# A change to a kernel

A Trainium2 kernel in Tile. Each change is traced through the code before it is run; then its result is given, and at the end why.

## The inputs

From the reference program:

~~~python
D_MODEL = 1024
BATCH = 1
SEQ = 1024
DEPTH = 1
SSM_WIDTH = D_MODEL // 2
SSM_GROUP = 16
SSM_GROUPS = SSM_WIDTH // SSM_GROUP
SSM_STATE = 64
SSM_CHUNK_MAX = 512
DT_MIN = 1e-3
DT_MAX = 1e-1
ATTN_HEADS = 8
HEAD_DIM = 64
ATTN_WIDTH = ATTN_HEADS * HEAD_DIM
IDX_HEADS = 8
IDX_DIM = 64
IDX_SCALE = (IDX_HEADS * IDX_DIM) ** -0.5
TOPK_MAX = 256
Q_BLOCK = 128
RMS_EPS = 1e-6
IN_WIDTHS = (
    SSM_WIDTH,
    SSM_WIDTH,
    ATTN_WIDTH,
    HEAD_DIM,
    HEAD_DIM,
    ATTN_WIDTH,
    IDX_HEADS * IDX_DIM,
    IDX_DIM,
    IDX_HEADS,
    D_MODEL,
    D_MODEL,
)
IN_COLS = sum(IN_WIDTHS)
IN_SPLITS = tuple(int(s) for s in np.cumsum(IN_WIDTHS)[:-1])
kernel_name = "hybrid_s5_dsa_gated_parallel"
_drawn_inputs = setup_inputs
def setup_inputs(seed: int = 0) -> dict:
    key = jax.random.key(seed)
    ks = jax.random.split(key, 20)
    f32 = jnp.float32
    G, N, P = SSM_GROUPS, SSM_STATE, SSM_GROUP
    def nrm(k, shape, std):
        return jax.random.normal(k, shape, f32) * std
    n_idx = jnp.arange(N, dtype=f32)
    return {
        "x": nrm(ks[0], (BATCH, SEQ, D_MODEL), 1.0),
        "c": nrm(ks[1], (BATCH, D_MODEL), 1.0),
        "norm_g": 1.0 + nrm(ks[2], (DEPTH, D_MODEL), 0.02),
        "w_mod": nrm(ks[3], (DEPTH, D_MODEL, 3 * D_MODEL), 0.5 * D_MODEL ** -0.5),
        "b_mod": nrm(ks[4], (DEPTH, 3 * D_MODEL), 0.01),
        "w_in": nrm(ks[5], (DEPTH, D_MODEL, IN_COLS), D_MODEL ** -0.5),
        "a_re": -0.5 + nrm(ks[6], (DEPTH, G, N), 0.01),
        "a_im": math.pi * n_idx + nrm(ks[7], (DEPTH, G, N), 0.01),
        "b_re": nrm(ks[8], (DEPTH, G, N, P), (2 * P) ** -0.5),
        "b_im": nrm(ks[9], (DEPTH, G, N, P), (2 * P) ** -0.5),
        "c_re": nrm(ks[10], (DEPTH, G, P, N), N ** -0.5),
        "c_im": nrm(ks[11], (DEPTH, G, P, N), N ** -0.5),
        "d_skip": nrm(ks[12], (DEPTH, SSM_WIDTH), 1.0),
        "log_dt": jax.random.uniform(ks[13], (DEPTH, G), f32,
                                     minval=math.log(DT_MIN), maxval=math.log(DT_MAX)),
        "w_glu": nrm(ks[14], (DEPTH, SSM_WIDTH, 2 * SSM_WIDTH), SSM_WIDTH ** -0.5),
        "b_glu": nrm(ks[15], (DEPTH, 2 * SSM_WIDTH), 0.01),
        "w_a_o": nrm(ks[16], (DEPTH, SSM_WIDTH, D_MODEL), SSM_WIDTH ** -0.5),
        "w_b_o": nrm(ks[17], (DEPTH, ATTN_WIDTH, D_MODEL), ATTN_WIDTH ** -0.5),
        "w_out": nrm(ks[18], (DEPTH, D_MODEL, D_MODEL), D_MODEL ** -0.5),
        "final_g": 1.0 + nrm(ks[19], (D_MODEL,), 0.02),
    }
def setup_inputs(seed=0):
    import zlib
    import numpy as np
    out = dict(_drawn_inputs(seed))
    spreads = {}
    factors = {'norm_g': 8.0,
     'b_mod': 8.0,
     'a_re': 64.0,
     'a_im': 64.0,
     'b_re': 64.0,
     'b_im': 64.0,
     'c_re': 64.0,
     'c_im': 64.0,
     'log_dt': 64.0,
     'b_glu': 58.521,
     'final_g': 7.936}
    for name, (base, spread) in spreads.items():
        noise = np.random.default_rng([zlib.crc32(name.encode()), seed]).standard_normal(out[name].shape)
        drawn = base * np.exp(spread * noise) if base else spread * noise
        out[name] = __import__('jax').numpy.asarray(drawn.astype(out[name].dtype))
    for name, factor in factors.items():
        out[name] = (out[name] * factor).astype(out[name].dtype)
    return out
~~~

## The kernel

This version passes the check below. Parts that the changes do not touch are left out, as marked.

~~~python
import math
from contextlib import ExitStack
import concourse.bass as bass
import concourse.tile as tile
from concourse import mybir
from concourse.masks import make_identity
from concourse._compat import with_exitstack
F32 = mybir.dt.float32
F32R = mybir.dt.float32r
BF = mybir.dt.bfloat16
I32 = mybir.dt.int32
AF = mybir.ActivationFunctionType
OP = mybir.AluOpType
AX = mybir.AxisListType
PSUM = bass.MemoryType.PSUM
DRAM = bass.MemoryType.DRAM
D = 1024
L = 1024
NT = L // 128
ND = D // 128
IDX_SCALE = 512.0 ** -0.5
TOPK = 256
EPS = 1e-6
NEG = -3.0e38
XA, ZA, Q, K, V, ZB, QI, KI, WI, GA, GB = (
    0, 512, 1024, 1536, 1600, 1664, 2176, 2688, 2752, 2760, 3784)
@with_exitstack
def tile_hybrid(ctx, tc, x, c, norm_g, w_mod, b_mod, w_in, a_re, a_im, b_re, b_im,
                c_re, c_im, d_skip, log_dt, w_glu, b_glu, w_a_o, w_b_o, w_out,
                final_g, out):
    nc = tc.nc
    x, norm_g, w_mod, b_mod, w_in = x[0], norm_g[0], w_mod[0], b_mod[0], w_in[0]
    a_re, a_im, b_re, b_im, c_re, c_im = (t[0] for t in (a_re, a_im, b_re, b_im, c_re, c_im))
    d_skip, log_dt, w_glu, b_glu = d_skip[0], log_dt[0], w_glu[0], b_glu[0]
    w_a_o, w_b_o, w_out, out = w_a_o[0], w_b_o[0], w_out[0], out[0]
    def f32(ap):
        return ap.bitcast(F32)
    const = ctx.enter_context(tc.tile_pool(name="const", bufs=1))
    wpool = ctx.enter_context(tc.tile_pool(name="wpool", bufs=2))
    stage = ctx.enter_context(tc.tile_pool(name="stage", bufs=3))
    hpool = ctx.enter_context(tc.tile_pool(name="hpool", bufs=1))
    psd = ctx.enter_context(tc.tile_pool(name="psd", bufs=2, space=PSUM))
    ps_a = ctx.enter_context(ExitStack())
    ps1 = ps_a.enter_context(tc.tile_pool(name="ps1", bufs=5, space=PSUM))
    spill = ctx.enter_context(tc.tile_pool(name="spill", bufs=1, space=DRAM))
    def bank(name):
        return ps1.tile([128, 512], F32, name=name, tag="b1")
    dense = [0, 3]
    def dense_bank(name):
        dense[0] += 1
        if dense[0] % dense[1] == 2:
            return ps1.tile([128, 512], F32, name=name, tag="d3", bufs=1)
        return psd.tile([128, 512], F32, name=name, tag="d")
    ident = const.tile([128, 128], F32, name="ident")
    make_identity(nc, ident)
    ones = const.tile([128, 1], F32, name="ones")
    nc.gpsimd.memset(ones, 1.0)
    def staged(name, dtype=F32, shape=(128, L)):
        return stage.tile(list(shape), dtype, name=name, tag="sg")
    def split(src, hi, lo, hi_eng=None, lo_eng=None):
        (hi_eng or nc.scalar.copy)(hi, src)
        (lo_eng or nc.vector).tensor_sub(lo, src, f32(hi))
    def order(later, earlier):
        tc.add_manual_dep(later.ins, earlier.ins.name, mybir.DependencyInfo(
            mybir.DependencyClass.NoSync, mybir.DependencyReason.DATA), reason="order")
    def rstd_of(t, n=1):
        a, b, y, r = (t[:, i * n:(i + 1) * n] for i in range(4))
        nc.vector.tensor_scalar(a, a, 1.0 / D, EPS, op0=OP.mult, op1=OP.add)
        nc.scalar.sqrt(b, a)
        nc.vector.reciprocal(y, b)
        if n == 1:
            nc.vector.scalar_tensor_tensor(b, y, a, y, op0=OP.mult, op1=OP.mult)
        else:
            nc.vector.tensor_mul(b, y, y)
            nc.vector.tensor_mul(b, b, a)
        nc.vector.tensor_scalar(b, b, -0.5, 1.5, op0=OP.mult, op1=OP.add)
        nc.vector.tensor_mul(r, y, b)
        return r
    first = []
    def behind(inst):
        if first:
            order(inst, first[-1])
    def load_w(src, c0, ncols, nkt, name, early=True, rows=None):
        with tc.high_priority() if early else ExitStack():
            raw = wpool.tile([128, nkt, ncols], F32, name=name + "_w", tag="wraw")
            cols_ = src[:, c0:c0 + ncols]
            if rows:
                for kt in range(nkt):
# ... lines 89 to 92 left out
            hi = wpool.tile([128, nkt, ncols], F32R, name=name + "_wh", tag="whi")
            lo = wpool.tile([128, nkt, ncols], F32R, name=name + "_wl", tag="wlo")
# ... lines 95 to 98 left out
    def pace(lead, number):
        Pace.lead, Pace.number, Pace.done = lead, number, 0
    def paced(inst):
        if Pace.done < Pace.number:
            after = Pace.lead[Pace.done * len(Pace.lead) // Pace.number]
            order(inst, after)
            Pace.done += 1
    def three(ps, wh, wl, rh, rl, first, last):
        paced(nc.tensor.matmul(ps, wh, rh, start=first, stop=False))
        paced(nc.tensor.matmul(ps, wh, rl, start=False, stop=False))
        mm = nc.tensor.matmul(ps, wl, rh, start=False, stop=last)
        paced(mm)
        return mm
    def parts(n, name):
        return ([hpool.tile([128, L], F32R, name=f"{name}_{e}{k}", tag=f"h_{e}{k}") for k in range(n)]
                for e in ("hi", "lo"))
    def project(src, c0, m, rh, rl, nkt, name, early=True, pieces=(0, 1), rows=None):
        wh, wl = load_w(src, c0, m, nkt, name, early, rows)
        for j in pieces:
            sl = slice(512 * j, 512 * j + 512)
            ps = dense_bank(f"{name}_ps")
            for kt in range(nkt):
                three(ps[:m], wh[:, kt], wl[:, kt], rh[kt][:, sl], rl[kt][:, sl],
                      kt == 0, kt == nkt - 1)
            yield ps[:m], sl
    T = 8
    yds = []
    qd = spill.tile([8, 128, L], F32, name="qd")
    kd = spill.tile([2, 128, L], F32, name="kd")
    vd = spill.tile([64, L], F32, name="vd")
    zad = spill.tile([4, 128, L], F32, name="zad")
    zbd = spill.tile([4, 128, L], F32, name="zbd")
    gad = spill.tile([ND, 128, L], F32, name="gad")
    gated = spill.tile([1, D], F32, name="gated")
    gbd = spill.tile([ND, 128, L], F32, name="gbd")
    s5 = ctx.enter_context(ExitStack())
    p2 = s5.enter_context(tc.tile_pool(name="p2a", bufs=1))
    with ExitStack() as st:
        p0 = st.enter_context(tc.tile_pool(name="p0", bufs=2))
        rows = p0.tile([32, 128], F32, name="rows", bufs=1)
        x_sb, wm, wq = [], [], []
        def load_x(t):
            x_sb.append(p0.tile([128, D], F32, name=f"x_sb{t}", tag="x_sb", bufs=8))
            nc.sync.dma_start(x_sb[t], x[128 * t:128 * t + 128])
        def load_mod(dt):
            wq.append(p0.tile([128, 384], F32, name=f"wq{dt}", tag="wq", bufs=3))
            nc.sync.dma_start(wq[dt], w_in[128 * dt:128 * dt + 128, QI:QI + 384])
            wm.append(p0.tile([128, ND, 2, 128], F32, name=f"wm{dt}", tag="wm", bufs=3))
            for s in range(2):
                dma = nc.sync.dma_start(wm[dt][:, :, s], w_mod[:, 1024 * s + 128 * dt:1024 * s + 128 * dt + 128].rearrange(
                    "(kt p) m -> p kt m", p=128))
            return dma
# ... lines 151 to 164 left out
        cols = const.tile([128, 32], F32, name="cols")
        nc.vector.tensor_copy(cols, ps[:, :32])
        sc = const.tile([128, 8], F32, name="sc")
        tanh = nc.scalar.activation(sc, cols[:, 0:8], AF.Tanh, scale=0.5)
        nc.vector.scalar_tensor_tensor(sc, sc, 1.0, cols[:, 0:8], op0=OP.add, op1=OP.mult)
        nc.vector.tensor_scalar_mul(sc, sc, 0.5)
        root = const.tile([128, 1], F32, name="root")
        order(nc.scalar.sqrt(root, ones), tanh)
        xT = [staged(f"xT{k}") if k < 2 else hpool.tile([128, L], F32, name=f"xT{k}", tag=f"h_lo{k}")
              for k in range(ND)]
        def turn(half):
            for t2 in range(4 * half, 4 * half + 4, 2):
                stat = p0.tile([128, 8], F32, name=f"st{t2}", tag="st", bufs=4)
                for t in (t2, t2 + 1):
                    junk = p0.tile([128, D], BF, name=f"junk{t}", tag="junk", bufs=1)
                    nc.scalar.activation(junk, x_sb[t], AF.Square, accum_out=stat[:, t - t2:t - t2 + 1])
                rstd = rstd_of(stat, 2)
                for t in (t2, t2 + 1):
# ... lines 183 to 194 left out
        def summed(dt):
            acc = p0.tile([128, 2, 128], F32, name=f"acc{dt}", tag="acc", bufs=2)
            ac2 = p0.tile([128, 2, 2, 128], F32, name=f"ac2{dt}", tag="ac2", bufs=2)
            ac3 = p0.tile([128, 2, 128], F32, name=f"ac3{dt}", tag="ac3", bufs=2)
# ... lines 199 to 202 left out
            for kt in (5, 6):
                nc.gpsimd.tensor_mul(ac2[:, kt - 5], wm[dt][:, kt],
                                     sc[:, kt:kt + 1, None].to_broadcast([128, 2, 128]))
            nc.scalar.activation(ac3, wm[dt][:, 7], AF.Copy, scale=sc[:, 7:8])
            nc.gpsimd.tensor_add(ac2[:, 0], ac2[:, 0], ac2[:, 1])
            nc.gpsimd.tensor_add(ac2[:, 0], ac2[:, 0], ac3)
# ... lines 209 to 211 left out
        def modulation(dt):
            wqh[dt], wql[dt] = (p0.tile([128, 384], F32R, name=f"wq{e}{dt}", tag=f"wq{e}", bufs=3) for e in "hl")
            split(wq[dt], wqh[dt], wql[dt], lo_eng=nc.gpsimd)
            summed(dt)
            ab[dt] = t = p0.tile([128, 2], F32, name=f"ab{dt}", tag="ab", bufs=3)
            nc.vector.tensor_add(t, mp[:, 2 * dt:2 * dt + 2], cols[:, 16 + dt:32:8])
            nc.vector.scalar_tensor_tensor(t[:, 1:2], t[:, 1:2], 1.0, cols[:, 8 + dt:9 + dt],
                                           op0=OP.add, op1=OP.mult)
# ... lines 220 to 224 left out
        for dt in range(ND):
            if dt and dt + 1 < ND:
                modulation(dt + 1)
            hf = p0.tile([128, L], F32, name=f"hf{dt}", tag="hf", bufs=2)
            scale, bias = ab[dt][:, 1:2], ab[dt][:, 0:1]
            for sl in [slice(512 * j, 512 * j + 512) for j in range(2)] if dt < 2 else [slice(0, L)]:
                nc.scalar.activation(h_hi[dt][:, sl], xT[dt][:, sl], AF.Identity, scale=scale, bias=bias)
                nc.scalar.activation(hf[:, sl], xT[dt][:, sl], AF.Identity, scale=scale, bias=bias)
                last_lo = nc.vector.tensor_sub(h_lo[dt][:, sl], hf[:, sl], f32(h_hi[dt][:, sl]))
                for m in range(3):
# ... lines 235 to 240 left out
    bipool = att.enter_context(tc.tile_pool(name="bipool", bufs=1, side="right"))
    search = ctx.enter_context(ExitStack())
    scpool = search.enter_context(tc.tile_pool(name="scpool", bufs=1, side="right"))
    def halved(pss):
        return [(ps, slice(512 * j, 512 * j + 512)) for j, ps in enumerate(pss)]
    def hi_lo(parts, name, n=128):
        hi, lo = staged(name + "_th", F32R), staged(name + "_tl", F32R)
        for ps, sl in parts:
            split(ps[:n], hi[:n, sl], lo[:n, sl])
        return f32(hi), f32(lo)
    def stack_q(parts, dst_a, dst_b, name):
        hi, lo = hi_lo(parts, name)
        nc.scalar.dma_start(f32(dst_a[0:64]), hi[0:64])
        nc.scalar.dma_start(f32(dst_a[64:128]), lo[0:64])
        nc.scalar.dma_start(f32(dst_b[0:64]), lo[64:128])
        nc.scalar.dma_start(f32(dst_b[64:128]), hi[64:128])
    def stack_k(parts, dst_h, dst_l, name):
        hi, lo = hi_lo(parts, name, 64)
        for o in (0, 64):
            nc.scalar.dma_start(f32(dst_h[o:o + 64]), hi[0:64])
            nc.scalar.dma_start(f32(dst_l[o:o + 64]), lo[0:64])
    def chunks(w):
        n = w if w <= 512 else w // 2
        return [(o, n) for o in range(0, w, n)]
    groups = ((7, 5, 3), (6, 4, 2))
    score, bias = {}, {}
    for i in range(NT):
        w = 128 * (i + 1)
        bias[i] = bipool.tile([128, w], BF, name=f"bias{i}")
        if i >= 2:
            score[i] = scpool.tile([128, w], F32, name=f"score{i}")
    least, most = (scpool.tile([128, 6], F32, name=n) for n in ("least", "most"))
    leads = []
    with ExitStack() as st:
        p1 = st.enter_context(tc.tile_pool(name="p1", bufs=1, reuse_waits="tile"))
        qs = p1.tile([128, 8, L], F32R, name="qi_s")
        ks = p1.tile([128, 2, L], F32R, name="ki_s")
        for m in range(3):
            stack_q(halved(qps[m]), qs[:, 2 * m], qs[:, 2 * m + 1], f"qi{m}")
        def small(name):
            return p2.tile([128, 48], F32, name=name)
        par = {}
        for nm, src in (("ar", a_re), ("ai", a_im)):
            rw = p1.tile([48, 128], F32, name=nm + "_rows", bufs=1)
# ... lines 285 to 297 left out
        sg, nsg = (p2.tile([128, 1], F32, name=n) for n in ("sg", "nsg"))
# ... lines 299 to 301 left out
        MAGIC = 12582912.0
        th, mag, n_ = small("th"), small("mag"), small("n_")
        e0, e1, ei = small("e0"), small("e1"), p2.tile([128, 48], I32, name="ei")
        def exp_(v):
            start = nc.vector.tensor_scalar(e0, v, 88.0, -87.0, op0=OP.min, op1=OP.max)
            nc.vector.tensor_scalar(n_, e0, 1.0 / math.log(2.0), MAGIC, op0=OP.mult, op1=OP.add)
            nc.vector.tensor_scalar(n_, n_, MAGIC, None, op0=OP.subtract)
            for cw in (0.693359375, -2.12194440e-4):
                nc.vector.scalar_tensor_tensor(e0, n_, -cw, e0, op0=OP.mult, op1=OP.add)
            nc.vector.tensor_scalar(ei, n_, 127.0, 8388608.0, op0=OP.add, op1=OP.mult)
            nc.vector.tensor_scalar_mul(e1, e0, 1.0 / 5040)
            for k in range(6, 0, -1):
                nc.vector.scalar_tensor_tensor(e1, e1, 1.0 / math.factorial(k), e0,
                                               op0=OP.add, op1=OP.mult)
            nc.vector.tensor_scalar(v, v, -87.0, None, op0=OP.is_ge)
            nc.vector.tensor_mul(v, v, f32(ei))
            nc.vector.scalar_tensor_tensor(v, e1, 1.0, v, op0=OP.add, op1=OP.mult)
# ... lines 319 to 323 left out
        nc.vector.tensor_scalar(n_, th, 1.0 / (2 * math.pi), MAGIC, op0=OP.mult, op1=OP.add)
        nc.vector.tensor_scalar(n_, n_, MAGIC, None, op0=OP.subtract)
        for cw in (6.28125, 0.0019350051879882812, 3.019916050e-07):
            nc.vector.scalar_tensor_tensor(th, n_, -cw, th, op0=OP.mult, op1=OP.add)
        nc.vector.tensor_scalar(th, th, 3.1415925, -3.1415925, op0=OP.min, op1=OP.max)
        sn, cs = small("sn"), small("cs")
        nc.scalar.activation(sn, th, AF.Sin)
        nc.scalar.activation(cs, th, AF.Sin, scale=0.5)
        nc.vector.tensor_mul(cs, cs, cs)
        nc.vector.tensor_scalar(cs, cs, -2.0, 1.0, op0=OP.mult, op1=OP.add)
# ... lines 334 to 346 left out
        nc.vector.scalar_tensor_tensor(t1, abr, -1.0, ai, op0=OP.add, op1=OP.mult)
        nc.vector.tensor_sub(cid, cid, t1)
        nc.vector.tensor_mul(cid, cid, den)
        nc.vector.tensor_scalar_mul(cid, cid, sg)
        pr, pi = (p2.tile([128, 32, 9], F32, name=n) for n in ("pr", "pi"))
        nc.vector.memset(pr[:, :, 0], 1.0)
        nc.vector.memset(pi[:, :, 0], 0.0)
        nc.vector.tensor_copy(pr[:, :, 1], abr[:, 0:32])
        nc.vector.tensor_copy(pi[:, :, 1], abi[:, 0:32])
        for k in (1, 2, 4):
            s_, d_ = slice(1, k + 1), slice(k + 1, 2 * k + 1)
            ur, ui = (p1.tile([128, 32, k], F32, name=f"{n}{k}", tag=n, bufs=1) for n in ("ur", "ui"))
            kr = pr[:, :, k:k + 1].to_broadcast([128, 32, k])
            ki = pi[:, :, k:k + 1].to_broadcast([128, 32, k])
            nc.vector.tensor_mul(ur, pi[:, :, s_], ki)
            nc.vector.tensor_mul(ui, pi[:, :, s_], kr)
            nc.vector.tensor_mul(pr[:, :, d_], pr[:, :, s_], kr)
            nc.vector.tensor_mul(pi[:, :, d_], pr[:, :, s_], ki)
            nc.vector.tensor_sub(pr[:, :, d_], pr[:, :, d_], ur)
            nc.vector.tensor_add(pi[:, :, d_], pi[:, :, d_], ui)
        prr, pir = (p2.tile([128, 32, 8], F32, name=n) for n in ("prr", "pir"))
        for s in range(T):
            nc.gpsimd.tensor_copy(prr[:, :, s], pr[:, :, 7 - s])
            nc.vector.tensor_scalar_mul(pir[:, :, s], pi[:, :, 7 - s], sg)
        wi = staged("wi")
        def with_wi(parts):
            for ps, sl in parts:
                yield ps, sl
                nc.scalar.copy(wi[64:72, sl], ps[64:72])
        stack_k(with_wi(project(w_in, KI, 72, h_hi, h_lo, ND, "ki", early=False)),
                ks[:, 0], ks[:, 1], "ki")
        stack_q(project(w_in, QI + 384, 128, h_hi, h_lo, ND, "qi3", early=False),
                qs[:, 6], qs[:, 7], "qi3")
        gsum = p1.tile([128, D], F32, name="gsum")
        for m in range(2 * ND):
            sl, kt = slice(512 * (m % 2), 512 * (m % 2) + 512), m // 2
            t = p1.tile([128, 512], F32, name=f"wg{m}", tag="wg", bufs=2)
            nc.sync.dma_start(t, w_mod[128 * kt:128 * kt + 128, 2048:3072][:, sl])
            b = sc[:, kt:kt + 1].to_broadcast([128, 512])
            if kt == 0:
                nc.gpsimd.tensor_mul(gsum[:, sl], t, b)
            else:
                nc.gpsimd.tensor_mul(t, t, b)
                nc.gpsimd.tensor_add(gsum[:, sl], gsum[:, sl], t)
        ps = bank("wi_ps")
        for i in range(2, NT):
            nc.tensor.transpose(ps[:, 8 * i:8 * i + 8], wi[64:72, 128 * i:128 * i + 128],
                                ident[64:72, 64:72])
        wi_t = p1.tile([128, NT, 8], F32, name="wi_t")
        nc.vector.tensor_copy(wi_t[:, 2:].rearrange("p i h -> p (i h)"), ps[:, 16:64])
        for i in groups[0] + groups[1]:
            w = 128 * (i + 1)
            for h in range(8):
                for o, n in chunks(w):
                    ps = bank(f"s{i}_{h}_{o}")
                    for e in range(2):
                        mm = nc.tensor.matmul(ps[:, :n], qs[:, h, 128 * i:128 * i + 128],
                                              ks[:, e, o:o + n], start=e == 0, stop=e == 1)
                    leads.append(mm)
                    r = p1.tile([128, 512], F32, name=f"r{i}_{h}_{o}", tag="r", bufs=3)
                    nc.scalar.activation(r[:, :n], ps[:, :n], AF.Relu, scale=IDX_SCALE)
                    dst = score[i][:, o:o + n]
                    if h == 0:
                        nc.vector.tensor_scalar_mul(dst, r[:, :n], wi_t[:, i, 0:1])
                    else:
                        nc.vector.scalar_tensor_tensor(dst, r[:, :n], wi_t[:, i, h:h + 1], dst,
                                                       op0=OP.mult, op1=OP.add)
            nc.vector.tensor_reduce(least[:, i - 2:i - 1], score[i], axis=AX.X, op=OP.min)
            nc.vector.tensor_reduce(most[:, i - 2:i - 1], score[i], axis=AX.X, op=OP.max)
            nc.gpsimd.affine_select(score[i][:, 128 * i:], score[i][:, 128 * i:],
                                    pattern=[[-1, 128]], compare_op=OP.is_ge, fill=NEG,
                                    base=0, channel_multiplier=1)
        for j in range(2):
            ps = bank(f"gate{j}")
            nc.tensor.matmul(ps[0:1], ones, gsum[:, 512 * j:512 * j + 512], start=True, stop=True)
            b = p1.tile([128, 512], F32, name=f"bgate{j}", tag="wg", bufs=2)[0:1]
            sl = slice(512 * j, 512 * j + 512)
            nc.sync.dma_start(b, b_mod[2048:3072].rearrange("(o d) -> o d", o=1)[:, sl])
            nc.vector.tensor_add(b, b, ps[0:1])
            nc.scalar.activation(b, b, AF.Copy, scale=0.25)
            nc.scalar.dma_start(gated[:, sl], b)
    pace(leads, 120)
    uds = []
    for m in range(4):
        xs = staged(f"xs{m}", F32, (128, T, 128))
        for ps, sl in project(w_in, XA + 128 * m, 128, h_hi, h_lo, ND, f"xa{m}", early=m > 1):
            nc.scalar.copy(xs[:, :, sl.start // T:sl.stop // T], ps.rearrange("p (c s) -> p s c", s=T))
        ud = spill.tile([8, 16, T, 128], F32, name=f"ud{m}")
        nc.scalar.dma_start(ud.rearrange("g p s c -> (g p) s c"), xs)
        uds.append(ud)
    p2a = p2
    p2 = s5.enter_context(tc.tile_pool(name="p2b", bufs=1, reuse_waits="tile"))
    def tmp(shape, name):
        return p2.tile(shape, F32, name=name, tag="tmp", bufs=3)
    def prep(shape, name):
        return p2.tile(shape, F32, name=name, tag="prep", bufs=2)
    bx, by, cx, cy = (p2a.tile([128, 32, 16], F32, name=n) for n in ("bx", "by", "cx", "cy"))
    b_s, b_w = tmp([128, 32, 16], "b_s"), tmp([128, 32, 16], "b_w")
    for o, (e0, e1) in ((0, (b_re, b_im)), (64, (b_im, b_re))):
        nc.scalar.dma_start(b_s[o:o + 64], e0.rearrange("g n p -> n g p"))
        nc.scalar.dma_start(b_w[o:o + 64], e1.rearrange("g n p -> n g p"))
    cb = crd[:, 0:32].rearrange("p (g o) -> p g o", o=1).to_broadcast([128, 32, 16])
    ib = cid[:, 0:32].rearrange("p (g o) -> p g o", o=1).to_broadcast([128, 32, 16])
    u, v = prep([128, 32, 16], "bu"), prep([128, 32, 16], "bv")
    nc.gpsimd.tensor_mul(bx, b_s, cb)
    nc.gpsimd.tensor_mul(u, b_w, ib)
    nc.gpsimd.tensor_add(bx, bx, u)
    nc.gpsimd.tensor_mul(by, b_w, cb)
    nc.gpsimd.tensor_mul(v, b_s, ib)
    nc.gpsimd.tensor_sub(by, by, v)
    for dst, e0, e1, nm in ((cx, c_re, c_im, "cxr"), (cy, c_im, c_re, "cyr")):
        rw = tmp([128, 4, 128], nm)
        for o, e in ((0, e0), (64, e1)):
            nc.scalar.dma_start(rw[:, :, o:o + 64], e.rearrange("(k g) p n -> (g p) k n", k=4))
        ps = bank(nm + "_ps")
        for k in range(4):
            nc.tensor.transpose(ps[:, 128 * k:128 * k + 128], rw[:, k], ident)
        flat = dst.rearrange("p g q -> p (g q)")
        nc.scalar.activation(flat, ps, AF.Copy, scale=nsg if dst is cx else -1.0)
    rw = p2a.tile([32, 16], F32, name="dsk_r")
    nc.scalar.dma_start(rw, d_skip.rearrange("(g p) -> g p", p=16))
    ps = bank("dsk_ps")
    nc.tensor.transpose(ps[:16, :32], rw, ident[:32, :32])
    dsk = p2a.tile([16, 32], F32, name="dsk")
    nc.vector.tensor_copy(dsk, ps[:16, :32])
    pm = mag[:, 32:48]
    wrot = p2.tile([128, 7, 2, 16], F32, name="wrot")
    def square(dr, di, r, i, name):
        u = tmp([128, 16], name)
        nc.vector.tensor_mul(u, i, i)
        nc.vector.scalar_tensor_tensor(di, r, 2.0, i, op0=OP.mult, op1=OP.mult)
        nc.vector.tensor_mul(dr, r, r)
        nc.vector.tensor_sub(dr, dr, u)
# ... lines 480 to 487 left out
    def rotation(j0):
        ct, st_ = (p2.tile([128, 8, 128], F32, name=f"{n}{j0}", tag=n) for n in ("ct", "sn_t"))
# ... lines 490 to 505 left out
    mks = [p2.tile([128, 4, T, 16], F32, name=f"mk{e}") for e in range(2)]
    for mk in mks:
        nc.gpsimd.memset(mk, 0.0)
    for m in range(4):
        u_sb = p2.tile([128, 8, 128], F32, name=f"u{m}", tag="u", bufs=2)
        nc.scalar.dma_start(u_sb, uds[m].rearrange("g p s c -> (p s) g c"))
        yd = spill.tile([T, 16, 8, 128], F32, name=f"yd{m}")
        for half in range(2):
# ... lines 514 to 517 left out
            def bk(ap):
                return ap[:, gs, None].to_broadcast([128, 4, 16, T])
            def bp(ap):
                return ap[:, gs, :, None].to_broadcast([128, 4, 16, T])
            nc.gpsimd.tensor_mul(mt, bk(prr), bp(bx))
            nc.gpsimd.tensor_mul(mu, bk(pir), bp(by))
            nc.gpsimd.tensor_add(mt, mt, mu)
            en = p2.tile([128, 4, 9, 16], F32, name=f"en{q}", tag="en", bufs=2)
            eu = prep([128, 4, T, 16], f"eu{q}")
            bt = lambda ap: ap[:, gs, 1:9, None].to_broadcast([128, 4, T, 16])
            bq = lambda ap: ap[:, gs, None].to_broadcast([128, 4, T, 16])
            nc.gpsimd.tensor_copy(en[:, :, 0], cx[:, gs])
            nc.gpsimd.tensor_mul(en[:, :, 1:9], bt(pr), bq(cx))
# ... lines 531 to 536 left out
            mi = p2.tile([128, 4, 128], F32, name=f"mi{q}", tag="mi", bufs=1)
# ... lines 538 to 543 left out
            ks_ = p2.tile([16, 4, T, 16], F32, name=f"k{q}", tag="kk", bufs=1)
            nc.scalar.copy(ks_.rearrange("p g t q -> p (g t q)"), ps[:16])
            dg = p2.tile([16, 4, 16], F32, name=f"dg{q}", tag="dg", bufs=1)
# ... lines 547 to 557 left out
            sp = p2.tile([128, 2, 2, 128], F32, name=f"sp{q}", tag="sp", bufs=2)
# ... lines 559 to 564 left out
            jr = slice(2 * (q % 4), 2 * (q % 4) + 2)
            cj, sj = ct[:, jr], sn_t[:, jr]
            cj2 = cj.rearrange("p (o j) c -> p o j c", o=1).to_broadcast([128, 2, 2, 128])
            sj2 = sj.rearrange("p (o j) c -> p o j c", o=1).to_broadcast([128, 2, 2, 128])
            d0 = p2.tile([128, 2, 2, 128], F32, name=f"d0{q}", tag="d0", bufs=1)
# ... lines 570 to 585 left out
            hs = p2.tile([128, 4, 128], F32, name=f"hs{q}", tag="hs", bufs=1)
# ... lines 587 to 591 left out
            ps = bank(f"y{q}_ps")
            for g in range(4):
                o = ps[:, 128 * g:128 * g + 128]
                nc.tensor.matmul(o, mk[:, g].rearrange("p t q -> p (t q)"), us[:, g],
                                 start=True, stop=False)
                nc.tensor.matmul(o, en[:, g, 1:9].rearrange("p t q -> p (t q)"), hs[:, g],
                                 start=False, stop=True)
            yg = p2.tile([128, 4, 128], F32, name=f"yg{q}", tag="yg", bufs=1)
            nc.scalar.activation(yg.rearrange("p g c -> p (g c)"), ps, AF.Gelu_apprx_tanh)
            nc.scalar.dma_start(yd[:, :, 4 * half:4 * half + 4].rearrange("t p g c -> (t p) g c"), yg)
        yds.append(yd)
    pace([], 0)
    rows2 = const.tile([8, 128], F32, name="rows2")
    nc.scalar.dma_start(rows2, b_glu.rearrange("(r d) -> r d", d=128))
    ps = bank("rows2_ps")
    nc.tensor.transpose(ps[:, :8], rows2, ident[:8, :8])
    bg = const.tile([128, 8], F32, name="bg")
    nc.vector.tensor_copy(bg, ps[:, :8])
    nc.vector.tensor_scalar_mul(bg[:, 4:8], bg[:, 4:8], 0.5)
    for m in range(4):
        stack_q(project(w_in, Q + 128 * m, 128, h_hi, h_lo, ND, f"q{m}"), qd[2 * m], qd[2 * m + 1], f"q{m}")
    t = staged("vraw")
    def with_v(parts):
        for ps, sl in parts:
            nc.scalar.copy(t[64:128, sl], ps[64:128])
            yield ps, sl
    stack_k(with_v(project(w_in, K, 128, h_hi, h_lo, ND, "kv")), kd[0], kd[1], "k")
    nc.scalar.dma_start(vd, t[64:128])
    def gates(c0, ms, dst, silu, name):
        for m in ms:
            t = staged(f"{name}s{m}")
            for ps, sl in project(w_in, c0 + 128 * m, 128, h_hi, h_lo, ND, f"{name}{m}"):
                nc.scalar.activation(t[:, sl], ps, AF.Tanh, scale=0.5)
                if silu:
                    nc.vector.scalar_tensor_tensor(t[:, sl], t[:, sl], 1.0, ps, op0=OP.add, op1=OP.mult)
            nc.scalar.dma_start(dst[m], t)
    gates(GA, range(ND), gad, False, "ga")
    gates(GB, range(2), gbd, False, "gb")
    gates(ZB, range(3), zbd, True, "zb")
    dense[:] = 0, 1
    gates(ZB, (3,), zbd, True, "zb")
    s5.close()
    for i in range(2):
        nc.gpsimd.memset(bias[i], 0.0)
        nc.gpsimd.affine_select(bias[i][:, 128 * i:], bias[i][:, 128 * i:],
                                pattern=[[-1, 128]], compare_op=OP.is_ge, fill=NEG,
                                base=0, channel_multiplier=1)
    sepool = search.enter_context(tc.tile_pool(name="sepool", bufs=1, side="right"))
    def scr(name, dtype=F32, n=6):
        return sepool.tile([128, n], dtype, name=name)
    def count(src, at, op, dst, name, dtype=BF):
        w = src.shape[1]
        j = sepool.tile([128, L], dtype, name=name, tag="cj" if dtype == BF else "cf", bufs=2)[:, :w]
        nc.vector.tensor_scalar(j, src, at, None, op0=op, op1=OP.add, accum_out=dst)
        return j
    STEPS = 12
    half = scr("half", n=STEPS + 2)
    for n in range(STEPS + 2):
        nc.gpsimd.memset(half[:, n:n + 1], 0.5 ** n)
    below, ranks = scr("below", n=1), scr("ranks", n=8)
    nc.gpsimd.memset(below, 0.5 - TOPK)
    for n in range(8):
        nc.gpsimd.memset(ranks[:, n:n + 1], float(TOPK - 1 - n))
    cge, cgt, at = scr("cge"), scr("cgt"), scr("at")
    best = sepool.tile([128, 6, 8], F32, name="best")
    step = sepool.tile([128, 6, STEPS + 2], F32, name="step")
    nc.vector.tensor_sub(most, most, least)
    nc.vector.tensor_mul(step, most[:, :, None].to_broadcast([128, 6, STEPS + 2]),
                         half[:, None].to_broadcast([128, 6, STEPS + 2]))
    mids, sides = ([[sepool.tile([128, 3], F32, name=f"{n}{g}", tag=f"{n}{g}", bufs=2)
                     for _ in range(STEPS + 1)] for g in range(2)] for n in ("mid", "side"))
    for g, tiles in enumerate(groups):
        for n, i in enumerate(tiles):
            nc.scalar.activation(mids[g][0][:, n:n + 1], least[:, i - 2:i - 1], AF.Identity,
                                 bias=step[:, i - 2, 1:2])
    for b in range(STEPS):
        for g, tiles in enumerate(groups):
            cnt = sepool.tile([128, 3], F32, name=f"cnt{g}_{b}", tag=f"cnt{g}", bufs=2)
            for n, i in enumerate(tiles):
                count(score[i], mids[g][b][:, n:n + 1], OP.is_gt, cnt[:, n:n + 1], f"cj{i}_{b}")
            nc.scalar.activation(sides[g][b], cnt, AF.Sign, bias=below)
            for n, i in enumerate(tiles):
                nc.scalar.activation(mids[g][b + 1][:, n:n + 1], sides[g][b][:, n:n + 1], AF.Identity,
                                     scale=step[:, i - 2, b + 2:b + 3], bias=mids[g][b][:, n:n + 1])
    for g, tiles in enumerate(groups):
        for n, i in enumerate(tiles):
            e = slice(i - 2, i - 1)
            nc.scalar.activation(sides[g][STEPS][:, n:n + 1], mids[g][STEPS][:, n:n + 1], AF.Identity,
                                 bias=step[:, i - 2, STEPS + 1:])
            w = 128 * (i + 1)
            j = count(score[i], sides[g][STEPS][:, n:n + 1], OP.is_gt, cgt[:, e], f"cj{i}_h", F32)
            nc.vector.scalar_tensor_tensor(j, j, NEG, score[i], op0=OP.mult, op1=OP.add)
            nc.vector.max(best[:, i - 2], j)
            nc.vector.scalar_tensor_tensor(best[:, i - 2], ranks, cgt[:, e], best[:, i - 2],
                                           op0=OP.is_equal, op1=OP.mult, accum_out=at[:, e])
            j = count(score[i], at[:, e], OP.is_ge, cge[:, e], f"cj{i}_g")
            nc.scalar.activation(bias[i], j, AF.Copy, scale=-NEG, bias=NEG)
    good = scr("good", n=6)
    sound = scr("sound", n=1)
    nc.vector.tensor_scalar(good, cge, float(TOPK), None, op0=OP.is_equal, op1=OP.add, accum_out=sound)
    flag = bank("flag_ps")
    nc.tensor.matmul(flag[0:1, 0:1], sound, ones, start=True, stop=True)
    rows_ok = scr("rows_ok", I32, 1)
    nc.vector.tensor_copy(rows_ok[0:1], flag[0:1, 0:1])
    found = nc.vector.value_load(rows_ok[0:1, 0:1])
    with tc.If(found < 6 * 128):
        bits = scr("bits", I32, 31)
        for b in range(31):
            nc.vector.memset(bits[:, b:b + 1], 1 << b)
        thr, d, cnt, need = scr("thr", I32), scr("d", I32), scr("cntb"), scr("need")
        for i in score:
            count(score[i], 0.0, OP.is_ge, cnt[:, i - 2:i - 1], f"cj{i}_s")
        nc.vector.tensor_scalar(thr, cnt, TOPK - 0.5, -1.0, op0=OP.is_lt, op1=OP.mult)
        nc.vector.tensor_tensor(thr, thr, bits[:, 30:31].to_broadcast([128, 6]), op=OP.bitwise_xor)
        for b in range(30, -1, -1):
            for i in score:
                e = slice(i - 2, i - 1)
                count(score[i], f32(thr[:, e]), OP.is_ge, cnt[:, e], f"cj{i}_b{b}")
            nc.vector.tensor_scalar(d, cnt, TOPK - 0.5, float(1 << b), op0=OP.is_lt, op1=OP.mult)
            nc.vector.tensor_tensor(thr, d, thr, op=OP.bitwise_xor)
            if b:
                nc.vector.tensor_tensor(thr, thr, bits[:, b - 1:b].to_broadcast([128, 6]), op=OP.bitwise_xor)
        for i in score:
            e, w = slice(i - 2, i - 1), 128 * (i + 1)
            tv = f32(thr[:, e])
            count(score[i], tv, OP.is_gt, cnt[:, e], f"cj{i}_t")
            nc.vector.tensor_scalar(need[:, e], cnt[:, e], -1.0, float(TOPK), op0=OP.mult, op1=OP.add)
            eq = sepool.tile([128, L], BF, name=f"eq{i}", tag="cj", bufs=2)[:, :w]
            cum = sepool.tile([128, L], F32, name=f"cum{i}", tag="cf", bufs=2)[:, :w]
            nc.vector.tensor_scalar(eq, score[i], tv, None, op0=OP.is_equal)
            nc.vector.tensor_tensor_scan(cum, eq, eq, 0.0, op0=OP.add, op1=OP.bypass)
            nc.vector.scalar_tensor_tensor(cum, cum, need[:, e], eq, op0=OP.is_le, op1=OP.mult)
            nc.vector.scalar_tensor_tensor(cum, score[i], tv, cum, op0=OP.is_gt, op1=OP.add)
            nc.vector.tensor_scalar(bias[i], cum, -NEG, NEG, op0=OP.mult, op1=OP.add)
    search.close()
    ps_a.close()
    bpool = ctx.enter_context(tc.tile_pool(name="bpool", bufs=1, reuse_waits="tile"))
    kpool = att.enter_context(tc.tile_pool(name="kpool", bufs=1, side="right", reuse_waits="tile"))
    b_hi = bpool.tile([128, 4, L], F32R, name="b_hi", tag="bh")
    b_lo = bpool.tile([128, 4, L], F32R, name="b_lo", tag="bl")
    leads = []
    with ExitStack() as st:
        p5 = st.enter_context(tc.tile_pool(name="p5", bufs=2, reuse_waits="tile"))
        psl, pst, psv = (st.enter_context(tc.tile_pool(name=n, bufs=2, space=PSUM))
                         for n in ("psl", "pst", "psv"))
        ks = kpool.tile([128, 2, L], F32R, name="k_s")
        nc.sync.dma_start(f32(ks), kd.rearrange("e p n -> p e n"))
        vs = kpool.tile([128, NT, 128], F32R, name="v_s")
        vt = p5.tile([128, L], F32, name="vt", tag="S", bufs=8)
        nc.sync.dma_start(vt[0:64], vd)
        ps = psl.tile([128, 512], F32, name="v_ps", tag="l")
        for j in range(NT):
            nc.tensor.transpose(ps[:, 64 * j:64 * j + 64], vt[0:64, 128 * j:128 * j + 128],
                                ident[:64, :64])
        pv = ps.rearrange("p (j d) -> p j d", j=NT)
        split(pv, vs[:, :, 0:64], vs[:, :, 64:128])
        qts, szs, Ss = {}, {}, {}
        def probs(i, g):
            w = 128 * (i + 1)
            if g == 0:
                qts[i] = p5.tile([128, 8, 128], F32R, name=f"qt{i}", tag="qt")
                nc.sync.dma_start(f32(qts[i]), qd[:, :, 128 * i:128 * i + 128].rearrange("h p n -> p h n"))
            qt = qts[i]
            for e2 in range(2):
                stt = p5.tile([128, 5, 2], F32, name=f"stt{i}_{g}_{e2}", tag="stt", bufs=4)
                mx, mx2, nm, sm, rc = (stt[:, e] for e in range(5))
                for j in range(2):
                    S = p5.tile([128, L], F32, name=f"S{i}_{g}_{e2}{j}", tag="S", bufs=8)
                    Ss[i, g, 2 * e2 + j] = S
                    for ci, (o, n) in enumerate(chunks(w)):
                        ps = psl.tile([128, 512], F32, name=f"l{i}_{g}_{e2}_{j}_{o}", tag="l")
# ... lines 763 to 766 left out
                        nc.vector.tensor_tensor_reduce(
                            out=S[:, o:o + n], in0=ps[:, :n], in1=bias[i][:, o:o + n],
                            scale=1.0, scalar=NEG, op0=OP.add, op1=OP.max,
                            accum_out=(mx, mx2)[ci][:, j:j + 1])
                        if not (e2 and j and o + n == w):
                            yield
# ... lines 773 to 776 left out
                for j in range(2):
                    nc.scalar.activation(S2[j], S2[j], AF.Exp, scale=0.125,
                                         bias=nm[:, j:j + 1], accum_out=sm[:, j:j + 1])
                nc.vector.reciprocal(rc, sm)
                for j in range(2):
                    nc.vector.tensor_scalar_mul(S2[j], S2[j], rc[:, j:j + 1])
            yield
        def turned(i, g, kb):
            ps = pst.tile([128, 512], F32, name=f"pt{i}_{g}_{kb}", tag="pt")
            for j in range(4):
                mm = nc.tensor.transpose(ps[:, 128 * j:128 * j + 128],
                                         Ss[i, g, j][:, 128 * kb:128 * kb + 128], ident)
            leads.extend([mm] * (4, 4, 3, 2, 2, 2, 2, 2)[i])
            ph = p5.tile([128, 512], F32R, name=f"ph{i}_{g}_{kb}", tag="ph")
            pl = p5.tile([128, 512], F32R, name=f"pl{i}_{g}_{kb}", tag="pl")
            split(ps, ph, pl)
            return ph, pl
        pvs = {}
        def weighted(i, g, kb, ph, pl):
            tok = slice(128 * i, 128 * i + 128)
            if kb == 0:
                pvs[i, g] = psv.tile([128, 512], F32, name=f"pv{i}_{g}", tag="pv")
                if g == 0:
                    szs[i] = p5.tile([128, 4, 128], F32, name=f"szb{i}", tag="szb", bufs=1)
# ... lines 801 to 805 left out
            if kb == i:
                a, b = slice(64 * g, 64 * g + 64), slice(64 - 64 * g, 128 - 64 * g)
                t = p5.tile([128, 4, 128], F32, name=f"pvt{i}_{g}", tag="pvt", bufs=1)
# ... lines 809 to 814 left out
        for _ in probs(*steps[0]):
            pass
        held = None
        for n, (i, g) in enumerate(steps):
            nxt = list(steps[n + 1:n + 2])
# ... lines 820 to 822 left out
            for kb in range(i + 1):
                new = (i, g, kb, *turned(i, g, kb))
                while done < n_l * min(1.0, 1.6 * (kb + 1) / (i + 1)):
                    next(gen, None)
                    done += 1
                if held:
# ... lines 829 to 843 left out
        for m in range(4):
# ... lines 845 to 848 left out
            for ps, sl in project(w_glu, 512 + 128 * m, 128, y_hi, y_lo, 4, f"glb{m}", rows="(g p)"):
                nc.scalar.activation(sb[:, sl], ps, AF.Tanh, scale=0.5, bias=bg[:, 4 + m:5 + m])
                nc.vector.scalar_tensor_tensor(z[:, sl], sb[:, sl], 1.0, z[:, sl], op0=OP.add, op1=OP.mult)
            for ps, sl in project(w_glu, 128 * m, 128, y_hi, y_lo, 4, f"gla{m}", rows="(g p)"):
                nc.vector.scalar_tensor_tensor(z[:, sl], ps, bg[:, m:m + 1], z[:, sl], op0=OP.add, op1=OP.mult)
                split(z[:, sl], z_hi[m][:, sl], z_lo[m][:, sl])
        def slot(name, tag, dtype=F32R):
            return hpool.tile([128, L], dtype, name=name, tag=tag)
# ... lines 857 to 868 left out
        def merge(m, pieces):
            g = staged(f"gm{m}_{pieces[0]}")
            o = slice(512 * pieces[0], 512 * pieces[-1] + 512)
            nc.sync.dma_start(g[:, o], gbd[m][:, o])
            for ps, sl in project(w_b_o, 128 * m, 128, bh, bl, 4, f"bo{m}", pieces=pieces):
                nc.vector.scalar_tensor_tensor(g[:, sl], g[:, sl], 1.0, ps, op0=OP.add, op1=OP.mult)
                nc.vector.scalar_tensor_tensor(g[:, sl], m1[m][:, sl], 0.5, g[:, sl],
                                               op0=OP.mult, op1=OP.add)
                split(g[:, sl], m_hi[m][:, sl], m_lo[m][:, sl])
# ... lines 878 to 881 left out
    p7 = ctx.enter_context(tc.tile_pool(name="p7", bufs=1, reuse_waits="tile"))
    gate = p7.tile([128, D], F32, name="gate")
# ... lines 884 to 886 left out
    for k, (m, pieces) in enumerate(steps):
        if m == 4:
            m_hi[m], m_lo[m] = (p7.tile([128, L], F32R, name=f"m_{e}{m}") for e in ("hi", "lo"))
# ... lines 890 to 892 left out
        wo_h[k], wo_l[k] = (p7.tile([128, D], F32R, name=f"wo_{e}{k}") if k < 7 else slot(f"wo_{e}{k}", M1[n])
                            for e, n in (("h", 3), ("l", 7)))
        t = wpool.tile([128, D], F32, name=f"wo{k}", tag="wraw")
# ... lines 896 to 898 left out
    pso = ctx.enter_context(tc.tile_pool(name="pso", bufs=6, space=PSUM))
    fg = bpool.tile([128, D], F32, name="fg", tag="bl")
    nc.sync.dma_start(fg, final_g.rearrange("(o d) -> o d", o=1).to_broadcast([128, D]))
    xy = bpool.tile([128, 4, D], F32, name="xy", tag="bh")
    for t in range(NT):
# ... lines 904 to 906 left out
        stat = const.tile([128, 8], F32, name=f"fs{t}", tag="fs", bufs=2)
        pieces = [(0, 512), (512, 512)] if t < NT - 1 else [(0, 512), (512, 256), (768, 256)]
        for n, (o, w) in enumerate(pieces):
            sl = slice(o, o + w)
            ps = pso.tile([128, 512], F32, name=f"o{t}_ps", tag="o")
# ... lines 912 to 915 left out
            nc.vector.tensor_add(y[:, sl], y[:, sl], xr[:, sl])
            nc.scalar.activation(xr[:, sl], y[:, sl], AF.Square, accum_out=stat[:, 4 + n:5 + n])
        nc.vector.tensor_add(stat[:, 0:1], stat[:, 4:5], stat[:, 5:6])
        if t < NT - 1:
# ... lines 920 to 922 left out
        else:
# ... lines 924 to 926 left out
            rstd = rstd_of(stat)
            nc.scalar.activation(y[:, a], y[:, a], AF.Copy, scale=rstd)
            nc.scalar.dma_start(out[tok, a], y[:, a])
            nc.vector.scalar_tensor_tensor(y[:, b], y[:, b], rstd, fg[:, b], op0=OP.mult, op1=OP.mult)
            nc.sync.dma_start(out[tok, b], y[:, b])
_INS = ["x", "c", "norm_g", "w_mod", "b_mod", "w_in", "a_re", "a_im", "b_re", "b_im", "c_re",
        "c_im", "d_skip", "log_dt", "w_glu", "b_glu", "w_a_o", "w_b_o", "w_out", "final_g"]
_OUTS = [((1, 1024, 1024), "float32")]
def kernel(**inputs):
# ... lines 936 to 942 left out
    for name in _INS:
        a = _np.ascontiguousarray(inputs[name])
        arrays[f"in_{name}_dram"] = a
        args.append(nc.dram_tensor(f"in_{name}_dram", a.shape, _mybir.dt.from_np(a.dtype),
                                   kind="ExternalInput").ap())
    for i, (shape, dtype) in enumerate(_OUTS):
        dt = _mybir.dt.from_np(_np.dtype(dtype))
        args.append(nc.dram_tensor(f"out_{i}_dram", shape, dt, kind="ExternalOutput").ap())
# ... lines 951 to 955 left out
~~~

## The check

Each version is built for the chip and then run in the instruction-level simulator with its race detector on. The run must end, and the outputs must be finite and agree with the reference within bounds. A version can fail by a data race, a semaphore race, a deadlock, NaN or inf, wrong values, a read of memory that it has not written, or a refusal by the build. The simulator fills memory that was never written with NaN and refuses most reads of bytes that still belong to an earlier tile. Tile gives a tile its slot at its first write; tiles of one tag take their slots in the order in which the code first writes them, while other ready work may be reordered; a deadlock over slots is found when the kernel is built. The race detector takes semaphore waits and drains, with what follows from them, as order. Queue order serves between TensorE's matmuls and transposes, except in the row-tile case below; on another engine it does not order a compute instruction's write after an earlier compute instruction's read, whatever the distance. It also counts as data races, when nothing orders them, two engines on one PSUM bank and 32-partition quadrant, reads included; two matmuls from different row tiles of one tiling mode into one bank and quadrant; and two Pool instructions in which different Q7 cores both read or both write the same 16 partitions, the cores being counted from each operand's start partition. A wait on an engine's compute instruction covers its earlier compute instructions. Most reads of SBUF or PSUM bytes last written under another tensor's name are refused, padding included.

## Change 1, to the kernel above

~~~diff
--- before.py
+++ after.py
@@ -407,7 +407,7 @@
                     nc.scalar.activation(r[:, :n], ps[:, :n], AF.Relu, scale=IDX_SCALE)
                     dst = score[i][:, o:o + n]
                     if h == 0:
-                        nc.vector.tensor_scalar_mul(dst, r[:, :n], wi_t[:, i, 0:1])
+                        nc.vector.tensor_scalar(dst, r[:, :n], wi_t[:, i, 0:1], 0.0, op0=OP.mult, op1=OP.add)
                     else:
                         nc.vector.scalar_tensor_tensor(dst, r[:, :n], wi_t[:, i, h:h + 1], dst,
                                                        op0=OP.mult, op1=OP.add)
@@ -652,8 +652,8 @@
     nc.gpsimd.memset(below, 0.5 - TOPK)
     for n in range(8):
         nc.gpsimd.memset(ranks[:, n:n + 1], float(TOPK - 1 - n))
-    cge, cgt, at = scr("cge"), scr("cgt"), scr("at")
-    best = sepool.tile([128, 6, 8], F32, name="best")
+    cgt = scr("cgt")
+    best = sepool.tile([128, 12, 8], F32, name="best")
     step = sepool.tile([128, 6, STEPS + 2], F32, name="step")
     nc.vector.tensor_sub(most, most, least)
     nc.vector.tensor_mul(step, most[:, :, None].to_broadcast([128, 6, STEPS + 2]),
@@ -679,16 +679,20 @@
             nc.scalar.activation(sides[g][STEPS][:, n:n + 1], mids[g][STEPS][:, n:n + 1], AF.Identity,
                                  bias=step[:, i - 2, STEPS + 1:])
             w = 128 * (i + 1)
-            j = count(score[i], sides[g][STEPS][:, n:n + 1], OP.is_gt, cgt[:, e], f"cj{i}_h", F32)
-            nc.vector.scalar_tensor_tensor(j, j, NEG, score[i], op0=OP.mult, op1=OP.add)
-            nc.vector.max(best[:, i - 2], j)
-            nc.vector.scalar_tensor_tensor(best[:, i - 2], ranks, cgt[:, e], best[:, i - 2],
-                                           op0=OP.is_equal, op1=OP.mult, accum_out=at[:, e])
-            j = count(score[i], at[:, e], OP.is_ge, cge[:, e], f"cj{i}_g")
-            nc.scalar.activation(bias[i], j, AF.Copy, scale=-NEG, bias=NEG)
+            g_ = count(score[i], sides[g][STEPS][:, n:n + 1], OP.is_gt, cgt[:, e], f"cj{i}_h")
+            j = sepool.tile([128, L], F32, name=f"j{i}", tag="cf", bufs=2)[:, :w]
+            top, out_ = best[:, 2 * i - 4], best[:, 2 * i - 3]
+            nc.vector.scalar_tensor_tensor(j, g_, NEG, score[i], op0=OP.mult, op1=OP.add)
+            nc.vector.max(top, j)
+            nc.vector.tensor_scalar(out_, ranks, cgt[:, e], NEG, op0=OP.is_lt, op1=OP.mult)
+            nc.vector.tensor_add(top, top, out_)
+            nc.vector.match_replace(j, top, j, -NEG)
+            nc.vector.scalar_tensor_tensor(g_, j, -0.5 * NEG, g_, op0=OP.is_ge, op1=OP.max)
+            nc.scalar.activation(bias[i], g_, AF.Copy, scale=-NEG, bias=NEG)
     good = scr("good", n=6)
     sound = scr("sound", n=1)
-    nc.vector.tensor_scalar(good, cge, float(TOPK), None, op0=OP.is_equal, op1=OP.add, accum_out=sound)
+    nc.vector.tensor_scalar(good, cgt, TOPK - 0.5, None, op0=OP.is_lt)
+    nc.vector.scalar_tensor_tensor(good, cgt, TOPK - 8.5, good, op0=OP.is_gt, op1=OP.mult, accum_out=sound)
     flag = bank("flag_ps")
     nc.tensor.matmul(flag[0:1, 0:1], sound, ones, start=True, stop=True)
     rows_ok = scr("rows_ok", I32, 1)
~~~

### Trace

1. Diff in order.
   - Hunk 1: the h == 0 write of `score[i]` becomes `tensor_scalar` with mult by `wi_t[:, i, 0:1]`, then add 0.0. Same buffers.
   - Hunk 2: `cge` and `at` go; `cgt` stays; `best` grows from [128, 6, 8] to [128, 12, 8].
   - Hunk 3, selection: the count writes a BF tile `g_` (tag "cj", 2 slots). `j` is an F32 tile (tag "cf", 2 slots). `top` and `out_` are rows 2i-4 and 2i-3 of `best`. New are `tensor_add(top, top, out_)`, `match_replace` and an in-place update of `g_`; `bias[i]` is written from `g_`.
   - Hunk 3, flag: `good` comes from two comparisons on `cgt`; `sound` is accumulated in the second.

2. Hunk 1: the operands are SBUF F32, a [128, 1] pointer scalar and an immediate, the form that `nc.vector.tensor_scalar(b, b, -0.5, 1.5, ...)` already uses. A zero from Relu times a negative weight was -0.0; adding 0.0 makes it +0.0. Later heads add r*w to that, and +0.0 + -0.0 is +0.0. No score value moves, and equal zeros now have one bit pattern.

3. Are removed names still read? `cge` fed only `good`, and `at` only the removed count; both reads are gone. The `tc.If` block uses `thr, d, cnt, need, bits`. Nothing dangles.

4. Indices of `best`: i = 2 gives rows 0 and 1, i = 4 gives 4 and 5, i = 7 gives 10 and 11, inside 12. Each `top` is first written by `nc.vector.max`, each `out_` by `tensor_scalar`, before being read. The space change is +192 bytes for `best` less two small tiles, too little to sum.

5. Slots. The loop order is i = 7, 5, 3, 6, 4, 2. Each trip takes one "cj" slot for `g_` and one "cf" slot for `j`. Trip 3 reuses trip 1's slots: `g_` of i = 7 is last read by the ScalarE `activation` into `bias[7]`, `j` of i = 7 by the VectorE `is_ge` step. Neither release depends on the third trip, so no cycle arises. Tile creates the cross-engine waits from these accesses. The "cj" size stays L BF elements and "cf" stays L F32. In the fallback, `eq` and `cum` take the same tags with the same types.

6. Count and `j`: `count` writes 0 or 1 into `g_`, with an F32 accumulator, as the bisection counts do. Then j = g_ * NEG + score. For g_ = 1, -3.0e38 plus a small score rounds to exactly -3.0e38. A causally masked score is -3.0e38 with g_ = 0, hence j = -3.0e38. Other columns keep their scores. All finite.

7. Which slots are disabled? `ranks[n]` is 255 - n, and `out_` is NEG where 255 - n < cgt, that is n >= 256 - cgt. For cgt = 255 slot 0 remains; for cgt = 248 all eight remain; for cgt = 252 slots 0 to 3 remain. The kept number is 256 - cgt, the shortfall to 256. Where not disabled, `out_` is 0 * NEG = -0.0, which leaves `top` unchanged.

8. Does a disabled slot select a wrong column? A disabled ordinary value becomes -3.0e38, which occurs in `j`. Columns with g_ = 1 hold that value and all lie in the causal part, before masked columns. A flag that stays sound needs at least 248 of them, and at most seven slots are disabled. If the instruction replaces one first occurrence per value, those replacements hit columns already chosen, and `max` with `g_` makes them harmless. The Trainium skill does not say how repeats are matched. Ties then go to the earlier column, as in the fallback.

9. Flag: `good` is cgt < 255.5, then (cgt > 247.5) * good, summed. All six tiles good gives 6 per row and 768 over 128 rows, matching `found < 6 * 128`. The range 248..255 agrees with step 7.

10. Range of the add: can `top` already hold -3.0e38 where `out_` is also NEG? Take i = 2, partition 0, position 256. It has 257 causal columns and 127 masked ones. The bisection moves `mids` up while the count is at least 256, and after STEPS = 12 the last `bias=step[:, i - 2, STEPS + 1:]` lifts the threshold by a further (most - least)/2^13. The result lies in a very narrow interval above the largest tried point with 256 or more. For this row that is near the bottom of the causal scores, where values are sparse, so cgt should be 255 or close to it.

11. Numbers for that row with cgt = 255: two causal columns are not chosen. `max` gives top[0] and top[1] as scores, and top[2..7] = -3.0e38, because every other column of `j` is -3.0e38. `out_` is NEG from n = 1 on. Then `nc.vector.tensor_add(top, top, out_)` gives top[1] = -3.0e38, and top[2..7] = -3.0e38 + -3.0e38 = -6.0e38. The largest fp32 magnitude is about 3.4e38, and VectorE computes in fp32, so these six become -inf.

12. Is that confined to a rare draw? Position 256 + p has 257 + p causal columns, leaving 257 + p - cgt unchosen ones. With cgt = 255 rows p = 0 to 5 leave 2 to 7, so some of the eight slots are -3.0e38 and disabled. At p = 0 any cgt from 250 to 255 overflows. Avoiding it there requires at most 249, i.e. seven or more scores within one final interval. The block runs unconditionally, before `found` is read, so the fallback cannot prevent the add. Tiles i >= 3 have at least 385 causal columns and are not exposed.

13. Does the -inf reach the output? `match_replace` looks for -inf in `j`, which has none; `j` and `bias` stay finite, so final values could be right. The removed code multiplied `best` by 0 or 1 and never exceeded 3.0e38. The fault is therefore an infinity stored in `best` on the way, and the check lists NaN or inf as a failure.

14. Remaining: `is_ge` against -0.5 * NEG = 1.5e38 picks only replaced columns; `bias` becomes 3.0e38 - 3.0e38 = 0 or -3.0e38, finite. The VectorE operands are all in SBUF and start at partition 0. No new engine pair lacks a tile dependency.

15. Weighing: selection, tie order, flag, slots and indices hold on the printed lines. The one fault is the sum of two NEG values in tile 2's first rows, all but certain to occur. Forecast: the run should stop on a non-finite value that `tensor_add(top, top, out_)` makes. Forecast: the run should stop on a non-finite value at `tensor_add(top, top, out_)`. The remaining doubt is whether an intermediate -inf that matches nothing is tolerated.

Verdict before the run: it produces NaN or inf (chance of passing: 30 in 100).

### Result

The version produced NaN or inf.

~~~text
NonfiniteError: best_3996 has 21 nonfinite elements, 2.05078125%
~~~

## Trying a fix

Steps 11 and 12 found it. One row of `best` holds 128 * 8 = 1024 elements, and 21 of them is 2.05078125%. That is 6+5+4+3+2+1, tile 2's rows p = 0 to 5 at cgt = 255. The disabling addend must not overflow when added to NEG.

~~~diff
--- before.py
+++ after.py
@@ -685,5 +685,5 @@
             nc.vector.scalar_tensor_tensor(j, g_, NEG, score[i], op0=OP.mult, op1=OP.add)
             nc.vector.max(top, j)
-            nc.vector.tensor_scalar(out_, ranks, cgt[:, e], NEG, op0=OP.is_lt, op1=OP.mult)
+            nc.vector.tensor_scalar(out_, ranks, cgt[:, e], 0.1 * NEG, op0=OP.is_lt, op1=OP.mult)
             nc.vector.tensor_add(top, top, out_)
             nc.vector.match_replace(j, top, j, -NEG)
~~~

A disabled slot now becomes about -3.0e37, or -3.3e38 where `top` already held NEG; both are finite in fp32 and neither value occurs in `j`. Enabled slots still add -0.0. No tile, engine or instruction is added. The new dependence is that `match_replace` leaves `j` alone for an unmatched value. The values that come of its handling of repeated scores, and of its in-place use of `j`, come to the test only now, behind the first fault. Chance of passing: 80 in 100.

The patched version passed the check.

The pass confirms that the patched sums stay finite and that the outputs agree; the patched version was not run on a chip. It cures the fault and gives up no part of the change. The forecast's "new dependence" on an unmatched value is not new: the -inf slots of the failing version matched nothing in `j` either. That repeated scores were met at `match_replace` is not shown, and hunk 1 was not tested alone.

## Why change 1 failed

The check's rule decides: nonfinite elements such as these, stored in `best` and read by `match_replace`, fail, even if no later result depends on them. That VectorE computes in fp32 is stated on the Trainium skill's VectorE page. Before the change, `best` was only multiplied by 0 or 1, so nothing grew past 3.0e38.

By the code, -inf equals nothing in `j`, and `j`, `g_` and `bias` stay finite, so likely only the checker objects; not run on a chip.

The trace in hindsight. Step 11 decided it, and step 12's rows 0 to 5 extend it to the full count.

Step 2 is false where it calls a pointer scalar and an immediate "the form that `nc.vector.tensor_scalar(b, b, -0.5, 1.5, ...)` already uses": that line has two immediates.

The result settles step 15's doubt: this intermediate -inf is not tolerated. Step 8's "If the instruction replaces one first occurrence per value" was a guess. In the patched version disabled slots match no column, so its pass says nothing about repeats of -3.0e38; equal scores in enabled slots still rest on that guess. Step 10's "should be 255 or close to it" was an estimate. With cgt at most 255, row p gives at most 6 - p infinities, so 21 is the most that tile 2 can give; it bears out 255 in all six rows, unless rounding lifted a count to 256.

To carry over. When a change adds a large negative sentinel to values that may already hold it, compute the sum against the fp32 limit in the rows with the fewest valid columns, even if the result is later ignored.
